# A change to a kernel

A Trainium2 kernel in raw Bass. Each change is traced through the code before it is run; then its result is given, and at the end why.

## The inputs

From the reference program:

~~~python
D_MODEL = 1024
BATCH = 1
SEQ = 128
DEPTH = 1
DEC_BATCH = 1
DEC_SEQ = 2048
PAST_LEN = 128
GRID_W = 64
D_HYENA = 512
D_RET = 512
N_RET_HEADS = 4
RET_HEAD_DIM = D_RET // N_RET_HEADS
RET_CHUNK = 128
SHORT_CONV = 3
FILTER_EMB = 33
FILTER_HIDDEN = 64
N_EXPERTS = 16
EC_CAPACITY_FACTOR = 2
D_EXPERT = 1024
ROPE_BASE = 10000.0
EPS = 1e-6
IN_COLS = 3 * D_HYENA + 4 * D_RET + 2 * D_MODEL
kernel_name = "hybrid_hyena_retention_ec_dit_step"
F32 = jnp.float32
~~~

The reference program's inputs, by name, type and shape:

~~~text
x_prompt: float32 [1, 128, 1024]
x_sample: float32 [1, 2048, 1024]
state_ret_fwd: float32 [1, 1, 4, 128, 128]
state_ret_bwd: float32 [1, 1, 4, 128, 128]
c: float32 [1, 1024]
c_ctx: float32 [1024]
w_mod: float32 [1, 1024, 6144]
b_mod: float32 [1, 6144]
norm1_g: float32 [1, 1024]
w_in: float32 [1, 1024, 5632]
hy_conv_w: float32 [1, 3, 1536]
hy_conv_b: float32 [1, 1536]
hy_f_w1: float32 [1, 33, 64]
hy_f_b1: float32 [1, 64]
hy_f_freq: float32 [1, 64]
hy_f_w2: float32 [1, 64, 64]
hy_f_b2: float32 [1, 64]
hy_f_w3: float32 [1, 64, 1024]
hy_decay: float32 [1, 1024]
hy_bias: float32 [1, 512]
ret_decay_fwd: float32 [1, 4]
ret_decay_bwd: float32 [1, 4]
ret_gn_g: float32 [1, 512]
w_hy_o: float32 [1, 512, 1024]
w_ret_o: float32 [1, 512, 1024]
w_out: float32 [1, 1024, 1024]
norm2_g: float32 [1, 1024]
w_router: float32 [1, 1024, 16]
w_e_gate: float32 [1, 16, 1024, 1024]
w_e_up: float32 [1, 16, 1024, 1024]
w_e_down: float32 [1, 16, 1024, 1024]
norm_f_g: float32 [1024]
~~~

## The kernel

This version passes the check below. Parts that the changes do not touch are left out, as marked.

~~~python
import numpy as np
import concourse.bass as bass
from concourse import mybir
from contextlib import ExitStack
F32 = mybir.dt.float32
I32 = mybir.dt.int32
BF16 = mybir.dt.bfloat16
F32R = mybir.dt.float32r
ALU = mybir.AluOpType
ACT = mybir.ActivationFunctionType
AX = mybir.AxisListType
P = 128
DM = 1024
# ... lines 14 to 16 left out
NT = NLAT + 1
# ... lines 18 to 21 left out
NE, CAP, CCAP = 16, 2 * LAT // 16, 2 * CTX // 16
# ... lines 23 to 27 left out
class Steps:
    def __init__(self, sem, steps):
        self.sem = sem
        self.steps, self.k, self.next = list(steps), len(steps), 0
        assert len(set(self.steps)) == self.k
    def give(self, eng):
        eng.sem_inc(self.sem, 2 * self.k)
# ... lines 35 to 54 left out
def makers(nc, ctx, s, phase):
    sb = lambda n, sh, dt=F32: ctx.enter_context(nc.sbuf_tensor(f"{phase}_{n}", sh, dt))
    pb = lambda n, sh: ctx.enter_context(nc.psum_tensor(f"{phase}_{n}", sh, F32))
    def sem(n):
        s["own"].append(s["stack"].enter_context(nc.semaphore(f"{phase}_{n}")))
        return s["own"][-1]
    return sb, pb, sem, lambda n, steps: Steps(sem(n), steps)
HAD = 16
def had(sp, *sems):
    for each in sems:
        for sem in each if isinstance(each, list) else [each]:
            sp.sem_inc(sem, HAD)
def retire(sp, s):
    for sem in s["last"]:
# ... lines 69 to 71 left out
def constants():
# ... lines 73 to 140 left out
    c["seg"] = np.concatenate([(q[:, None] // 8 == q[None, :] // 8), (q[:, None] // 8 == q[None, :] // 8) &
                               (q[:, None] < q[None, :])], 1)
    c["sel"] = (q[:, None] % 32 == np.arange(2)[None, :])
    c["band"] = (q[:, None] // CCAP == np.arange(8)[None, :])
# ... lines 145 to 150 left out
def phase_filters(nc, d, s):
# ... lines 152 to 157 left out
    with ExitStack() as ctx:
        sb, pb, sem, counted = makers(nc, ctx, s, "filters")
# ... lines 160 to 198 left out
        PR, AR, GR = counted("pe_mod_row", ["row"]), counted("act_mod_row", ["row"]), counted("pool_mod_row", ["row"])
# ... lines 200 to 205 left out
        with nc.Block() as block:
            @block.sync
            def _(sp):
# ... lines 209 to 254 left out
                sp.wait_ge(GR.sem, GR.at(CH - 1, "row"))
# ... lines 256 to 259 left out
                for h in range(2):
                    sp.wait_ge(kst[h], 16 * 4 + HAD)
                sp.wait_ge(outs, 32)
            @block.tensor
            def _(pe):
# ... lines 265 to 280 left out
                def mod_row(t):
                    pe.wait_ge(AM.sem, AM.at(t, "parts"))
                    pe.wait_ge(AR.sem, AR.at(t - 1, "row"))
                    pe.matmul(pmt[0:2, :], sel[:], parts[:, t % 2, :], start=True, stop=True).then_inc(*PR.inc("row"))
# ... lines 285 to 325 left out
                for p in range(NP):
# ... lines 327 to 333 left out
                    if p == COLUMNS_AT:
                        pe.wait_ge(GR.sem, GR.at(3, "row"))
                        pe.wait_ge(AR.sem, AR.at(4, "row"))
# ... lines 337 to 348 left out
            def _(act):
# ... lines 350 to 371 left out
                def spectrum(t):
                    act.wait_ge(PS.sem, PS.at(t, "spec"))
                    if t < N2:
                        act.wait_ge(kst[t // 4 % 2], 16 * (t // 8) + HAD)
                        act.activation(spec[:, t // 4 % 2, t % 4, :], ps[:, t % 2, :], ACT.Copy).then_inc(*AS.inc("spec"))
                    else:
                        act.activation(cspec[:, t - N2, :], ps[:, t % 2, :], ACT.Copy).then_inc(*AS.inc("spec"))
                def mod_parts(t):
                    act.wait_ge(PM.sem, PM.at(t, "parts"))
                    act.wait_ge(PR.sem, PR.at(t - 2, "row"))
                    act.activation(parts[:, t % 2, :], pm, ACT.Copy).then_inc(*AM.inc("parts"))
                def mod_row(t):
                    act.wait_ge(PR.sem, PR.at(t, "row"))
                    act.activation(mrow[:, 512 * t:512 * t + 512], pmt[0:2, :], ACT.Copy).then_inc(*AR.inc("row"))
# ... lines 386 to 481 left out
            def _(g):
                GR.give(g)
                g.wait_ge(lc, 16 * 4)
                for t in range(CH):
                    cut = slice(512 * t, 512 * t + 512)
                    g.wait_ge(AR.sem, AR.at(t, "row"))
                    g.tensor_tensor(mrow[:, cut], mrow[:, cut], bmod[:, cut], ALU.add).then_inc(*GR.inc("row"))
# ... lines 489 to 515 left out
    o["norm_f_g"] = c(x["norm_f_g"].reshape(1, DM))
    o["w_router"] = c(x["w_router"][0].reshape(KT, P, NE).transpose(1, 0, 2))
    gate, up = (x[n][0].reshape(NE, KT, P, KT, P).transpose(0, 3, 2, 1, 4).reshape(NE, KT, P, DM)
                for n in ("w_e_gate", "w_e_up"))
    rows = {"g": gate, "u": up, "d": x["w_e_down"][0].reshape(NE, KT, P, DM)}
    o["w_stream"] = c(np.stack([rows[n[0]][:, int(n[1])] for n in STREAM], 1).reshape(NE * NS, P, DM))
    return o
EARLY = 8
TILE_WORDS = 17 * 512
PIECES = [(n, k) for n in range(4) for k in range(0, KT, 2)]
def persistent(nc, ctx):
    sb = lambda n, sh, dt=F32: ctx.enter_context(nc.sbuf_tensor(n, sh, dt))
    sem = lambda n: ctx.enter_context(nc.semaphore(n))
    s = {
        "own": [], "last": [], "stack": ExitStack(), "last_stack": ExitStack(),
        "ident": sb("ident", [P, P]),
        "lg": sb("log_decays", [P, 8]),
# ... lines 533 to 538 stand in the diff
    }
    base = nc.sbuf_base
    s["w_early"] = nc.alloc_sbuf_tensor_at("w_early", [P, EARLY, 1024], F32, offset=base)
    s["x_early"] = nc.alloc_sbuf_tensor_at("x_early", [P, 2, DM], F32, offset=base + 4 * TILE_WORDS)
    s["rope_early"] = nc.alloc_sbuf_tensor_at("rope_early", [P, 2, 512], F32, offset=base + 4 * (TILE_WORDS + 2 * DM))
    return s
def log_decays_vector(v, lg, raw, tmp, done_a, done_v):
    a, y, w, r, e = (tmp[:, n, :] for n in range(5))
    v.scalar_tensor_tensor(a, raw[:], -1.0, raw[:], ALU.mult, ALU.max).then_inc(done_v, 1)
    v.wait_ge(done_a, 1)
    v.tensor_scalar(w, y, 1.0, None, ALU.add).then_inc(done_v, 1)
    v.wait_ge(done_a, 2)
    v.tensor_scalar(a, w, -1.0, 1e-30, ALU.add, ALU.max).then_inc(done_v, 1)
    v.wait_ge(done_v, 3)
    v.reciprocal(e, a).then_inc(done_v, 1)
    v.wait_ge(done_v, 4)
    v.tensor_tensor(e, e, r, ALU.mult).then_inc(done_v, 1)
# ... lines 556 to 568 left out
def phase_tokens(nc, d, s):
    with ExitStack() as ctx:
        sb, pb, sem, counted = makers(nc, ctx, s, "tokens")
# ... lines 572 to 603 left out
        ldc, lds = sem("ld_c"), sem("ld_state")
        early, ldw = s["w_early"], s["ld_w_early"]
# ... lines 606 to 623 left out
        with nc.Block() as block:
            @block.sync
            def _(sp):
                had(sp, hst, qst, vst, kst, sst)
                sp.dma_start(raw[:], d["ret_decay"].partition_broadcast(P)).then_inc(ldc, 16)
                sp.dma_start(expo[:], d["expo"]).then_inc(ldc, 16)
                sp.dma_start(gn[:], d["ret_gn_g"].partition_broadcast(P)).then_inc(ldc, 16)
# ... lines 631 to 664 left out
                for m in range(EARLY, len(PIECES)):
                    n, k = PIECES[m]
                    sp.wait_ge(w_dve, m - EARLY + 1)
                    sp.dma_start(early[:, m % EARLY].rearrange("p (a b) -> p a b", b=512), d["w_qkvg"][n, :, k:k + 2, :])\
                      .then_inc(ldw[m % EARLY], 16)
                sp.wait_ge(w_dve, len(PIECES))
                sp.dma_start(state[:, 0, :], d["state_f"]).then_inc(lds, 16)
                sp.wait_ge(ldc, 48)
                sp.wait_ge(lds, 16)
# ... lines 674 to 679 left out
                for h in range(2):
                    rounds = (NT + 1 - h) // 2
                    sp.wait_ge(qst[h], 16 * rounds + HAD)
                    sp.wait_ge(vst[h], 32 * rounds + HAD)
                    sp.wait_ge(kst[h], 16 * rounds + HAD)
                    sp.wait_ge(sst[h], 16 * (NLAT // 2) + HAD)
                sp.wait_ge(hst, 16 * NT + HAD)
# ... lines 687 to 741 left out
            def _(act):
# ... lines 743 to 752 left out
                def split(m):
                    n, k = PIECES[m]
                    act.wait_ge(ldw[m % EARLY], 16 * (m // EARLY + 1))
                    act.activation(wh[:, n, k:k + 2].rearrange("p a b -> p (a b)"), early[:, m % EARLY], ACT.Copy)\
# ... lines 757 to 765 left out
                def scale(t, h):
                    act.wait_ge(VF.sem, VF.at(t, "rstd"))
                    act.activation(xn[:], x[:, h, :], ACT.Copy, scale=rstd[:, h:h + 1]).then_inc(*AF.inc("xn"))
                def turned(t, h, cond):
                    act.wait_ge(PF.sem, PF.at(t, "xT"))
                    act.wait_ge(hst, 16 * t + HAD)
# ... lines 772 to 779 left out
                    act.activation(hh[:, h].rearrange("p a b -> p (a b)"), hT[:].rearrange("p a b -> p (a b)"),
                                   ACT.Copy).then_inc(*AF.inc("high"))
# ... lines 782 to 785 left out
                def back_1(t, h, k):
                    act.wait_ge(PB.sem, PB.at(t, "v"))
                    act.wait_ge(vst[h], 32 * k + HAD)
                    act.wait_ge(GB.sem, GB.at(t - 2, "vzb"))
                    act.activation(vs[:, h, :], pq[2][:], ACT.Copy).then_inc(*AB.inc("v"))
# ... lines 791 to 793 left out
                    act.wait_ge(qst[h], 16 * k + HAD)
                    for n, name in enumerate(("qT", "kT")):
                        act.activation(qkT[:, h, n, :], qt[n][:], ACT.Copy).then_inc(*AB.inc(name))
                    act.wait_ge(PB.sem, PB.at(t, "kvb"))
                    act.wait_ge(kst[h], 16 * k + HAD)
                    act.activation(kvb[:, h, :], pq[3][:], ACT.Copy).then_inc(*AB.inc("kvb"))
# ... lines 800 to 827 left out
            def _(v):
# ... lines 829 to 836 left out
                def turned(t, h, cond):
                    v.wait_ge(PF.sem, PF.at(t, "xT"))
                    v.wait_ge(hst, 16 * t + HAD)
# ... lines 840 to 877 left out
                def back_2(t, h, k):
                    v.wait_ge(PB.sem, PB.at(t, "kvf"))
                    context = isinstance(t, int) and t == NLAT
                    if isinstance(t, int) and t == 0:
                        v.wait_ge(lds, 16)
                    if not context:
                        v.wait_ge(sst[1 - h], 16 * (k + h) + HAD)
# ... lines 885 to 903 left out
                v.wait_ge(ldc, 48)
# ... lines 905 to 927 left out
            def _(g):
                GB.give(g)
                g.wait_ge(cs, 4)
                g.wait_ge(ldc, 48)
# ... lines 932 to 950 left out
def phase_hyena_in(nc, d, s):
    GR = N2 // 4
    NB = len(COLUMNS)
    with ExitStack() as ctx:
        sb, pb, sem, counted = makers(nc, ctx, s, "hyin")
# ... lines 956 to 983 left out
        ldc = sem("ld_hyc")
        xst = sem("st_x2")
# ... lines 986 to 1002 left out
        with nc.Block() as block:
            @block.sync
            def _(sp):
                had(sp, xst, cst, ust)
                sp.dma_start(conv[:], d["conv"].rearrange("i p z k -> p i z k")).then_inc(ldc, 16)
                sp.dma_start(f1[:], d["f1u"]).then_inc(ldc, 16)
# ... lines 1009 to 1021 left out
                for i in range(CB):
# ... lines 1023 to 1027 left out
                    if i + 1 < CB:
                        weights(i + 1, 1)
                        sp.wait_ge(VC.sem, VC.at(i, "b2"))
                        sp.dma_start(d["x2"][i], c[:, 0, 1:ZW - 1]).then_inc(xst, 16)
# ... lines 1032 to 1036 left out
                sp.dma_start(d["x2"][CB - 1], c[:, 0, 1:ZW - 1]).then_inc(xst, 16)
                retire(sp, s)
                sp.wait_ge(xst, 16 * CB + HAD)
                sp.wait_ge(cst, 16 * CB + HAD)
                for h in range(2):
                    sp.wait_ge(ust[h], 16 * CB * GR // 2 + HAD)
            @block.tensor
            def _(pe):
                for steps in (PZ, PT, PS):
                    steps.give(pe)
                pe.wait_ge(ldc, 32)
# ... lines 1048 to 1095 left out
            def _(act):
                for steps in (AZ, AS, AW):
                    steps.give(act)
                act.wait_ge(ldc, 32)
                def split(i, m):
# ... lines 1101 to 1103 left out
                    act.activation(wh[:, slot].rearrange("p a b -> p (a b)"), raw[:].rearrange("p a b -> p (a b)"),
                                   ACT.Copy).then_inc(*AW.inc(f"w{m}"))
                def spectrum(i, g):
                    act.wait_ge(PS.sem, PS.at(i, f"S{g}"))
                    act.wait_ge(ust[g % 2], 16 * (i * (GR // 2) + g // 2) + HAD)
                    act.activation(us[:, g % 2].rearrange("p (q r) c -> p r q c", r=2),
                                   ps[:, :, 0:256].rearrange("p r (q c) -> p r q c", c=P), ACT.Copy).then_inc(*AS.inc(f"S{g}"))
                def columns(i, m, b):
# ... lines 1112 to 1116 left out
                    mm = act.activation(z[:, place_of(at):place_of(at) + lat], pz[:, bank(i, m, b), 0:lat], ACT.Copy)
                    if lat < n:
                        mm = act.activation(z[:, place_of(LAT):place_of(LAT) + n - lat], pz[:, bank(i, m, b), lat:n], ACT.Copy)
                    mm.then_inc(*AZ.inc(zs[m][b]))
                split(0, 0)
                for m in range(len(PIECES)):
                    act.wait_ge(hld[m % 4], 16 * (m // 4 + 1))
                    src, at = piece(m)
                    act.activation(at(hh), src, ACT.Copy).then_inc(h_act, 1)
                act.wait_ge(pads, 1)
                for i in range(CB):
                    for m in range(3):
# ... lines 1129 to 1140 left out
                        if m == 0:
                            act.wait_ge(xst, i * 16 + HAD)
# ... lines 1143 to 1151 left out
            def _(v):
                for steps in (VC, VT, VW):
                    steps.give(v)
                v.wait_ge(ldc, 32)
# ... lines 1156 to 1161 left out
                def turned(i, g):
                    if g == GR:
                        v.wait_ge(PT.sem, PT.at(i, "TC"))
                        v.wait_ge(cst, 16 * i + HAD)
# ... lines 1166 to 1212 left out
def phase_middle(nc, d, s):
# ... lines 1214 to 1219 left out
    with ExitStack() as ctx:
        sb, pb, sem, counted = makers(nc, ctx, s, "middle")
# ... lines 1222 to 1256 left out
        on = sb("on", [P, 2, 512])
# ... lines 1258 to 1263 left out
        py, pcr, pcy = bank[:, 0:4, :], bank[:, 0:2, :], bank[:, 4, :]
# ... lines 1265 to 1277 left out
        ldc = sem("ld_c5")
# ... lines 1279 to 1291 left out
        with nc.Block() as block:
            @block.sync
            def _(sp):
# ... lines 1295 to 1330 left out
                sp.dma_start(dist[:].rearrange("p a b -> p (a b)"), d["dist"]).then_inc(ldc, 16)
                sp.dma_start(back_state[:, 0, :], d["state_b"]).then_inc(ldc, 16)
# ... lines 1333 to 1341 left out
                for r in range(ROUNDS):
# ... lines 1343 to 1348 left out
                    if r == DONE:
                        load_x2(0)
                        load_x2(1)
                        for h in range(2):
                            sp.wait_ge(stp[h], 16 * PAIRS // 2 + HAD)
# ... lines 1354 to 1366 left out
                for h in range(2):
                    sp.wait_ge(sty[h], 16 * CB // 2 + HAD)
                    sp.wait_ge(st[h], 16 * ((ROUNDS + 1 - h) // 2) + HAD)
            @block.tensor
            def _(pe):
# ... lines 1372 to 1439 left out
                pe.wait_ge(ldc, 32)
# ... lines 1441 to 1475 left out
            def _(act):
                for steps in (AS, AB, AD, AY):
                    steps.give(act)
                def front(t):
                    act.wait_ge(PS.sem, PS.at(t, "k"))
                    for b in range(2):
                        act.wait_ge(VS.sem, VS.at(t - 2, f"a{b}"))
                        act.activation(kk[:, t % 2, b, :], pk[:, b, :], ACT.Copy).then_inc(*AS.inc(f"k{b}"))
                def back(t):
                    act.wait_ge(stp[t % 2], 16 * (t // 2) + HAD)
                    act.wait_ge(PB.sem, PB.at(t, "q"))
                    act.activation(q[:, t % 2, :], pq[:], ACT.Copy).then_inc(*AB.inc("q"))
# ... lines 1488 to 1494 left out
                def copy(r):
                    h = r % 2
                    act.wait_ge(PY.sem, PY.at(r, "yT"))
                    act.wait_ge(st[h], 16 * (r // 2) + HAD)
                    act.activation(yT[:, h].rearrange("p a b -> p (a b)"), pY[:], ACT.Copy).then_inc(*AY.inc("yT"))
# ... lines 1500 to 1502 left out
                act.wait_ge(ldc, 32)
# ... lines 1504 to 1524 left out
            def _(v):
# ... lines 1526 to 1560 left out
                def hyena(i, groups):
# ... lines 1562 to 1564 left out
                    v.wait_ge(sty[h], 16 * (i // 2) + HAD)
# ... lines 1566 to 1571 left out
                v.wait_ge(ldc, 32)
# ... lines 1573 to 1616 left out
            def _(g):
# ... lines 1618 to 1620 left out
                g.wait_ge(ldc, 32)
# ... lines 1622 to 1643 left out
def phase_merge(nc, d, s):
# ... lines 1645 to 1647 left out
    with ExitStack() as ctx:
        sb, pb, sem, counted = makers(nc, ctx, s, "merge")
# ... lines 1650 to 1665 left out
        py = pb("py6", [P, 2, 2, 512])
# ... lines 1667 to 1681 left out
        with nc.Block() as block:
            @block.sync
            def _(sp):
# ... lines 1685 to 1747 left out
                for h in range(2):
                    sp.wait_ge(st[h], 16 * ROUNDS * HC // 2 + HAD)
# ... lines 1750 to 1779 left out
            def _(act):
                for steps in (AS, AH, AY):
                    steps.give(act)
                def split_h(r, k):
# ... lines 1784 to 1786 left out
                    act.activation(hh[:, 2 * k:2 * k + 2, 0:n], hT[:, k, :, 0:n], ACT.Copy).then_inc(*AH.inc(f"h{k}"))
                def split_y(r, k):
# ... lines 1789 to 1791 left out
                    act.activation(vh[:, 2 * k:2 * k + 2, 0:n], y[:, k % 2, :, 0:n], ACT.Copy).then_inc(*AY.inc(f"y{k}"))
                def split_gates(c, j):
                    act.wait_ge(gld[j], 16 * (c + 1))
                    act.activation(wh[:, c % HC, j].rearrange("p a b -> p (a b)"), raw[:, j].rearrange("p a b -> p (a b)"),
                                   ACT.Copy).then_inc(g_act, 1)
                def split_projections(c):
                    act.wait_ge(wld, 32 * (c + 1))
                    act.activation(yh[:, c % HC].rearrange("p a b c -> p (a b c)"), yraw[:].rearrange("p a b c -> p (a b c)"),
                                   ACT.Copy).then_inc(y_act, 1)
# ... lines 1801 to 1843 left out
            def _(v):
# ... lines 1845 to 1882 left out
                for r in range(ROUNDS):
# ... lines 1884 to 1887 left out
                    for c in range(HC):
# ... lines 1889 to 1900 left out
                        v.wait_ge(AS.sem, AS.at(r, f"gh{c}"))
                        v.wait_ge(PS.sem, PS.at(r, f"yh{c}"))
                        v.wait_ge(st[p], r * 32 + (16 * (c // 2) + HAD))
                        v.tensor_tensor(m[:, p, 0:n], py[:, p, 0, 0:n], gate[:, p, 0, 0:n], ALU.mult)\
                         .then_inc(*VS.inc(f"a{c}"))
                        v.wait_ge(AS.sem, AS.at(r, f"gr{c}"))
                        v.wait_ge(PS.sem, PS.at(r, f"yr{c}"))
                        v.tensor_tensor(part[:, p, 0:n], py[:, p, 1, 0:n], gate[:, p, 1, 0:n], ALU.mult)\
                         .then_inc(*VS.inc(f"b{c}"))
                        v.wait_ge(VS.sem, VS.at(r, f"b{c}"))
                        v.tensor_tensor(m[:, p, 0:n], m[:, p, 0:n], part[:, p, 0:n], ALU.add)\
                         .then_inc(*VS.inc(f"m{c}"))
                    if r == NB - 1:
                        for c in (HC - 2, HC - 1):
                            split_projections(HC + c)
ROW = DM + NE
def phase_out(nc, d, s):
# ... lines 1918 to 1928 stand in the diff
        shift = sb("shift2", [P, 2, DM])
        gn = sb("gn2", [P, DM])
# ... lines 1931 to 1940 stand in the diff
        mx = sb("mx", [P, 2])
        ex = sb("ex", [P, 2, NE])
        sm = sb("sm", [P, 2])
# ... lines 1944 to 1950 stand in the diff
        mld = [sem(f"ld_m{h}") for h in range(2)]
        ld = [sem(f"ld_t{h}") for h in range(2)]
        xst = [sem(f"st_x{h}") for h in range(2)]
        rst = [sem(f"st_row{h}") for h in range(2)]
        cv, cw = sem("consts6"), sem("router_cleared")
        PF = counted("pe_proj", ["o"])
        PB, PQ, PR = counted("pe_turn", ["hT"]), counted("pe_router_parts", ["q"]), counted("pe_router", ["r"])
        AF, VF = counted("act_m", ["high"]), counted("dve_m", ["low"])
        AB, AQ, AR = counted("act_rows", ["sq", "std", "hT"]), counted("act_router_parts", ["q"]), counted("act_router", ["ex"])
        VA, VB = counted("dve_sums", ["t1", "x"]), counted("dve_rows", ["rstd", "h2a", "h2", "hT"])
        VR = counted("dve_router", ["mx", "rs", "aff", "row"])
        def slot(t, h):
            return 2 if isinstance(t, int) and t == NT - 1 else h
        with nc.Block() as block:
            @block.sync
            def _(sp):
                had(sp, xst, rst)
# ... lines 1968 to 1970 left out
                def load_x(t, h, k):
                    sp.wait_ge(VB.sem, VB.at(t - 2, "h2a"))
                    sp.wait_ge(xst[h], 16 * k + HAD)
                    sp.dma_start(x[:, h, :], d["xs"][take(t, 1)]).then_inc(ld[h], 16)
                def stores(t, h, k, more):
# ... lines 1976 to 1979 left out
                    sp.dma_start(d["xacc"][take(at, P), :], x[:, h, :]).then_inc(xst[h], 16)
                    if more:
                        load_x(t + 2, h, k + 1)
                def store_row(t, h):
                    at = t * P if isinstance(t, int) else sp.snap(t * P)
                    sp.wait_ge(VR.sem, VR.at(t, "row"))
                    sp.dma_start(d["h2"][take(at, P), :], row[:, slot(t, h), :]).then_inc(rst[h], 16)
                load(0, 0, 0)
                for j, (c, k) in enumerate(PIECES):
                    sp.dma_start(w[:, k:k + 2, c:c + 512], d["w_out"][:, k:k + 2, c:c + 512]).then_inc(wld[j], 16)
                load(1, 1, P)
                sp.wait_ge(cw, 1)
                sp.dma_start(wr[:, :, 0:NE], d["w_router"]).then_inc(ldw, 16)
                sp.dma_start(fold[:], d["fold"]).then_inc(ldw, 16)
                sp.dma_start(gn[:], d["norm2_g"].partition_broadcast(P)).then_inc(ldw, 16)
                for n in range(2):
                    for dst, col in ((gate, 2), (shift, 3), (scale, 4)):
                        sp.dma_start(dst[:, n, :], d["mod"][n:n + 1, DM * col:DM * col + DM].partition_broadcast(P))\
# ... lines 1998 to 2003 stand in the diff
                        stores(i * 2 + (h + 1), 1 - h, i + h, True)
                        store_row(i * 2 + h, h)
                for t in range(LOOP + 1, NT + 1):
                    if t < NT:
                        stores(t, t % 2, t // 2, t + 2 < NT)
# ... lines 2009 to 2016 stand in the diff
                PB.give(pe)
                PQ.give(pe)
                PR.give(pe)
                def front(t, h, k):
                    pe.wait_ge(AF.sem, AF.at(t, "high"))
                    pe.wait_ge(VF.sem, VF.at(t, "low"))
                    pe.wait_ge(VA.sem, VA.at(t - 2, "t1"))
                    for j in range(2):
                        cols = slice(512 * j, 512 * j + 512)
                        for q in range(KT):
                            if q % 2 == 0:
                                pe.wait_ge(w_dve, 4 * j + q // 2 + 1)
                            mm = product(pe, po[:, h, cols], (mh[:, h, q, :], ml[:, h, q, :]), (wh[:, q, cols], wl[:, q, cols]),
                                         q == 0, q == KT - 1)
                    mm.then_inc(*PF.inc("o"))
                def turn(t, h):
# ... lines 2033 to 2035 left out
                    for q in range(KT):
                        mm = pe.transpose(tp[:, P * q:P * q + P], row[:, slot(t, h), P * q:P * q + P], s["ident"][:])
# ... lines 2038 to 2050 left out
                pe.wait_ge(ldw, 16 * 9)
# ... lines 2052 to 2069 left out
            def _(act):
# ... lines 2071 to 2075 left out
                def front(t, h, k):
                    act.wait_ge(mld[h], 16 * (k + 1))
                    act.wait_ge(PF.sem, PF.at(t - 2, "o"))
                    act.activation(mh[:, h].rearrange("p a b -> p (a b)"),
                                   mT[:, h].rearrange("p a b -> p (a b)"), ACT.Copy).then_inc(*AF.inc("high"))
# ... lines 2081 to 2086 left out
                def turned(t, h):
                    act.wait_ge(PB.sem, PB.at(t, "hT"))
                    act.wait_ge(PR.sem, PR.at(t - 2, "r"))
                    act.activation(hT[:, h, 0:4].rearrange("p a b -> p (a b)"), tp[:, 0:512], ACT.Copy)\
                       .then_inc(*AB.inc("hT"))
                def parts(t, h):
                    act.wait_ge(PQ.sem, PQ.at(t, "q"))
                    act.activation(part[:, h, :], pr[:, h, P:2 * P], ACT.Copy).then_inc(*AQ.inc("q"))
# ... lines 2095 to 2099 left out
                for j, (c, k) in enumerate(PIECES):
                    act.wait_ge(wld[j], 16)
                    act.activation(wh[:, k:k + 2, c:c + 512], w[:, k:k + 2, c:c + 512], ACT.Copy).then_inc(w_act, 1)
                front(1, 1, 0)
                norm(0, 0)
                front(2, 0, 1)
                turned(0, 0)
                with act.Fori(0, LOOP // 2, 1) as i:
                    for h in range(2):
                        norm(i * 2 + (h + 1), 1 - h)
                        front(i * 2 + (h + 3), 1 - h, i + h + 1)
                        parts(i * 2 + h, h)
                        turned(i * 2 + (h + 1), 1 - h)
                        router(i * 2 + h, h)
                norm(NT - 2, 1)
                parts(NT - 3, 0)
                turned(NT - 2, 1)
                norm(NT - 1, 0)
                parts(NT - 2, 1)
                router(NT - 3, 0)
                router(NT - 2, 1)
# ... lines 2121 to 2126 stand in the diff
                VB.give(v)
                v.memset(wr[:], 0.0).then_inc(cw, 1)
                v.memset(eps[:], EPS).then_inc(cv, 1)
                def front(t, h):
                    v.wait_ge(AF.sem, AF.at(t, "high"))
                    v.tensor_tensor(ml[:, h].rearrange("p a b -> p (a b)"), mT[:, h].rearrange("p a b -> p (a b)"), mh[:, h].rearrange("p a b -> p (a b)").bitcast(F32),
                                    ALU.subtract).then_inc(*VF.inc("low"))
                VF.give(v)
                VR.give(v)
                front(0, 0)
                for j, (c, k) in enumerate(PIECES):
                    v.wait_ge(w_act, j + 1)
                    v.tensor_tensor(wl[:, k:k + 2, c:c + 512], w[:, k:k + 2, c:c + 512],
                                    wh[:, k:k + 2, c:c + 512].bitcast(F32), ALU.subtract).then_inc(w_dve, 1)
                front(1, 1)
                v.wait_ge(ldw, 16 * 9)
                v.scalar_tensor_tensor(scale[:], scale[:], 1.0, gn[:].unsqueeze(1).broadcast_to([P, 2, DM]),
# ... lines 2144 to 2151 left out
                def norm(t, h, k, n):
                    v.wait_ge(AB.sem, AB.at(t, "std"))
                    v.reciprocal(ssq[:, h:h + 1], ssq[:, h:h + 1]).then_inc(*VB.inc("rstd"))
                    if slot(t, h) < 2:
                        v.wait_ge(rst[h], 16 * k + HAD)
                    v.wait_ge(VB.sem, VB.at(t, "rstd"))
                    v.scalar_tensor_tensor(row[:, slot(t, h), 0:DM], x[:, h, :], ssq[:, h:h + 1], scale[:, n, :],
                                           ALU.mult, ALU.mult).then_inc(*VB.inc("h2a"))
                    v.wait_ge(VB.sem, VB.at(t, "h2a"))
                    v.tensor_tensor(row[:, slot(t, h), 0:DM], row[:, slot(t, h), 0:DM], shift[:, n, :], ALU.add).then_inc(*VB.inc("h2"))
# ... lines 2162 to 2168 left out
                def router(t, h):
# ... lines 2170 to 2175 left out
                    v.tensor_scalar(row[:, slot(t, h), DM:ROW], ex[:, h, :], sm[:, h:h + 1], None, ALU.mult)\
                     .then_inc(*VR.inc("row"))
# ... lines 2178 to 2211 left out
    return ("d", int(name[1])) if name[0] == "d" else ("gu", 2 * int(name[1]) + (name[0] == "u"))
def named(kind, n):
    return f"d{n}" if kind == "d" else f"{'gu'[n % 2]}{n // 2}"
COUNT = {"gu": 2 * KT, "d": KT}
def phase_experts(nc, d, s):
    DIGITS = 15
    with ExitStack() as ctx:
        sb, pb, sem, counted = makers(nc, ctx, s, "experts")
        raw = {kind: sb(f"w_raw_{kind}", [P, STAGES[kind], DM]) for kind in STAGES}
        wh = {kind: sb(f"w_high_{kind}", [P, RINGS[kind], DM], F32R) for kind in RINGS}
        wl = {kind: sb(f"w_low_{kind}", [P, RINGS[kind], DM], F32R) for kind in RINGS}
        caps = sb("caps", [P, 2])
        lay = sb("pos_slot", [P, 5, P])
        pos, slot = lay[:, 0:3, :], lay[:, 3:5, :].rearrange("p a b -> p (a b)")
        thr = sb("thr", [P, 2], I32)
        cand = sb("cand", [P, 2, 3], I32)
        bit = sb("bit", [P, 2, 3], I32)
# ... lines 2229 to 2239 stand in the diff
        below = sb("below", [P, NLAT, CAP], BF16)
        below_c = sb("below_c", [P, CCAP], BF16)
        ones = sb("ones", [P, 1], BF16)
        ids = sb("ids", [P, 2, 3], I32)
        sids = sb("sids", [P, 2, 3], I32)
        vals = sb("vals", [P, 2, 3])
        xs = sb("xg", [P, 3, ROW])
        xh = sb("xT_high", [P, 2, KT, SLOTS], F32R)
        xl = sb("xT_low", [P, 2, KT, SLOTS], F32R)
        act_g = sb("act_g", [P, SLOTS])
        full = sb("full", [P, 2, CAP])
        full_c = sb("full_context", [P, KT, CCAP])
        hh = sb("hid_high", [P, 2, CAP], F32R)
        hl = sb("hid_low", [P, 2, CAP], F32R)
        warm = sb("silu_first", [P, 1])
        ye = sb("ye", [P, 3, DM])
        gf = sb("gf", [P, DM])
        spot = sb("final_spot", [P, DM])
        junk = lay[:].rearrange("p a b -> p (a b)").bitcast(BF16)[:, 0:DM]
        rms = sb("final_rms", [P, NT + 3])
        eps = sb("final_eps", [P, 1])
        cid = sb("final_cid", [P, 1], I32)
        arr, prob, over, tie, scan = (ye[:].rearrange("p a b -> p (a b)")[:, 3 * P * n:3 * P * n + 3 * P]
# ... lines 2263 to 2269 stand in the diff
        pr, pi, pn = bank[:, 2:4, :], bank[:, 7, SLOTS:SLOTS + 8], bank[:, 6, 0:3]
# ... lines 2271 to 2277 stand in the diff
        pc = sem("pool_spare")
        CG, CP = counted("pool_gather", ["carry"]), counted("pool_add", ["before", "added"])
        spare = sb("spare9", [P, 4])
# ... lines 2281 to 2287 stand in the diff
        Q1 = counted("pe_route", ["prob", "above", "ahead", "slots", "pos"])
        PW = counted("pe_stream", STREAM + ["context"])
        PI = counted("pe_ids", ["ids"])
        PX = counted("pe_xT", [f"x{k}" for k in range(KT)])
        P0, A0, V0 = (counted(f"{n}_xT_first", [f"g{n}" for n in range(len(GROUPS))]) for n in ("pe", "act", "dve"))
        PD = counted("pe_dn", [f"d{n}" for n in range(4)])
        AW, VW = counted("act_high", STREAM), counted("dve_low", STREAM)
        AG = counted("act_g", [f"g{f}" for f in range(KT)])
        AX, VX = (counted(f"{n}_xT", [f"x{k}" for k in range(KT)]) for n in ("act", "dve"))
        VG = counted("dve_hid", [f"{n}{f}" for f in range(KT) for n in "mcl"])
        AH = counted("act_hid", [f"h{f}" for f in range(KT)])
        AC = counted("act_ctx", [f"c{j}" for j in range(4)])
        VM = counted("dve_below", [f"m{n}" for n in range(NLAT)] + ["mc"])
        VI = counted("dve_ids", ["i0", "i2"])
        VK = counted("dve_keep", ["s0", "s2", "v0", "v2"])
        VD = counted("dve_dn", [f"d{n}" for n in range(4)] + ["c"])
# ... lines 2304 to 2316 left out
        two = below[:].rearrange("p n c -> p (n c)").bitcast(F32)
        spots = [spot[:], two[:, 0:DM], two[:, DM:2 * DM]] + [xs[:, n, 0:DM] for n in range(3)] +                 [ye[:, n, :] for n in range(3)] + [raw["gu"][:, n, :] for n in range(3)]
        def turn_of(t):
            return SPOT[:t].count(SPOT[t])
        SQUARES = {2: (0, 2), 3: (2, 5), 4: (5, 8), 5: (8, 11), 6: (11, 14), 7: (14, NT)}
        SCALED = {3: 0, 5: 1, 6: 2, 7: 3}
        def final(e):
            return isinstance(e, int) and e == LAST
        def tile_out(t):
            return d["y_sample"][t * P:t * P + P, :] if t < NLAT else d["y_prompt"]
        def experts(eng, body):
            for e in range(NE):
                body(e, e % 2, e // 2, e + 1 < NE, e + 2 < NE)
        def ahead(e, at):
            return (e, at) if at < NS else (e + 1, at - NS)
        def back(e, kind, n):
            return (e, named(kind, n)) if n >= 0 else (e - 1, named(kind, n + COUNT[kind]))
# ... lines 2334 to 2341 stand in the diff
                    sp.dma_start(gate2[:, n, :], d["mod"][n:n + 1, 5 * DM:6 * DM].partition_broadcast(P)).then_inc(ldc, 16)
                sp.dma_start(gf[:], d["norm_f_g"].partition_broadcast(P)).then_inc(ldf, 16)
                def loads(e):
                    for at, name in enumerate(STREAM):
                        kind, n = place(name)
                        j = n % STAGES[kind]
                        r, freed = back(e, kind, n - STAGES[kind])
                        sp.wait_ge(VW.sem, VW.at(r, freed))
                        if kind == "d":
                            sp.wait_ge(PW.sem, PW.at(r, "context"))
                        sp.dma_start(raw[kind][:, j:j + 1, :], d["w_stream"][take(e * NS + at, 1)].rearrange("e p c -> p e c"))\
                          .then_inc(rld[kind][j], 16)
                retire(sp, s)
                with sp.Fori(0, NE, 1) as e:
                    loads(e)
                sp.wait_ge(PW.sem, PW.at(NE - 1, "context"))
            @block.tensor
            def _(pe):
                for steps in (PW, PI, PX, PD, P0):
                    steps.give(pe)
                pe.sem_inc(PX.sem, KT)
                for steps in (QB, QC, Q1):
                    steps.give(pe)
                pe.wait_ge(R0.sem, R0.at(0, "as"))
# ... lines 2366 to 2372 stand in the diff
                        mm = pe.matmul(pn, seg_b[:, 0:P], reach[:, :, t], start=(t == 0), stop=(t == CCAP - 1))
                    mm.then_inc(*QC.inc("sum"))
                    pe.wait_ge(RB.sem, RB.at(i, "count"))
                    pe.matmul(pi[:, 0:3], seg_b[:, 0:P], cnt[:], start=True, stop=True).then_inc(*QB.inc("sum"))
                for name, ready, half, src in (("above", "gc", 0, cnt[:, 0:2]), ("ahead", "e1", 1, ends[:]), ("slots", "f1", 1, ends[:])):
                    pe.wait_ge(R1.sem, R1.at(0, ready))
                    pe.matmul(pi[:, 0:2], seg_b[:, P * half:P * half + P], src, start=True, stop=True)\
                      .then_inc(*Q1.inc(name))
                pe.wait_ge(R1.sem, R1.at(0, "q1"))
                for n in range(3):
                    mm = pe.transpose(pr[:, 1, P * n:P * n + P], scan[:, n, :], s["ident"][:])
                mm.then_inc(*Q1.inc("pos"))
                pe.wait_ge(R1.sem, R1.at(0, "ones"))
                def index(e):
                    pe.wait_ge(VM.sem, VM.at(e, "mc"))
                    pe.wait_ge(VI.sem, VI.at(e - 1, "i2"))
                    for half in range(2):
# ... lines 2390 to 2470 left out
            def _(act):
# ... lines 2472 to 2474 left out
                act.sem_inc(AX.sem, KT)
                for steps in (AH, AW, AC, AF):
                    steps.give(act)
                def split(e, at):
# ... lines 2479 to 2483 left out
                    act.activation(wh[kind][:, n % RINGS[kind], :], raw[kind][:, r, :], ACT.Copy).then_inc(*AW.inc(name))
# ... lines 2485 to 2488 left out
                            yield r, to
                def turned(e, h, q, src):
                    act.wait_ge(PX.sem, PX.at(e, f"x{q}"))
                    act.activation(xh[:, h, q, :], src[:, 0:SLOTS], ACT.Copy).then_inc(*AX.inc(f"x{q}"))
                def squares(t0, t1):
                    for t in range(t0, t1):
                        act.wait_ge(xld[SPOT[t]], 16 * (turn_of(t) + 1))
                        if t:
                            act.wait_ge(AF.sem, AF.at(0, f"sq{t - 1}"))
                        act.activation(junk[:], spots[SPOT[t]], ACT.Square, scale=DM ** -0.5, accum_out=rms[:, t:t + 1])\
                           .then_inc(*AF.inc(f"sq{t}"))
                        for b, (t0, t1) in enumerate(BATCHES):
                            if t == t1 - 1:
                                roots(b)
                def roots(b):
                    t0, t1 = BATCHES[b]
# ... lines 2505 to 2512 stand in the diff
                    act.wait_ge(P0.sem, P0.at(0, f"g{n}"))
                    act.activation(xh[:, 0, :, at:at + m], first(n), ACT.Copy).then_inc(*A0.inc(f"g{n}"))
                def body(e, h, k, one, two):
                    act.activation(warm[:], s["ident"][:, 0:1], ACT.Silu)
                    for f in range(KT):
                        todo = list(splits(e, f, one))
                        for r, to in todo[0:2]:
                            split(r, to)
                        act.wait_ge(PW.sem, PW.at(e, f"g{f}"))
                        act.wait_ge(VG.sem, VG.at(e, f"c{f - 1}") if f else VG.at(e - 1, f"c{KT - 1}"))
                        act.activation(act_g[:], pg[:, 0:SLOTS], ACT.Silu).then_inc(*AG.inc(f"g{f}"))
                        if one and f >= KT // 2:
                            if f == KT // 2:
                                act.wait_ge(PW.sem, PW.at(e - 1, f"u{KT - 1}"))
                            turned(e + 1, 1 - h, 2 * f - KT, px)
                        for r, to in todo[2:3]:
# ... lines 2529 to 2531 left out
                        act.activation(hh[:, f % 2, :], full[:, f % 2, :], ACT.Copy).then_inc(*AH.inc(f"h{f}"))
# ... lines 2533 to 2541 left out
                    for c in range(4):
                        act.activation(ye[0:CCAP, 2, CUT * c:CUT * c + CUT], pcx[32 * c:32 * c + CCAP, 0:CUT], ACT.Copy)\
                           .then_inc(*AC.inc(f"c{c}"))
                    if final(e):
                        for n, (at, m) in enumerate(GROUPS):
                            act.wait_ge(VF.sem, VF.at(0, f"s{n}"))
                            act.wait_ge(AF.sem, AF.at(0, f"r{n - 1}" if n else "std3"))
                            act.activation(junk[0:m, :], ye[0:m, n, :], ACT.Square, scale=DM ** -0.5,
# ... lines 2550 to 2554 left out
            def _(v):
                for steps in (VG, VM, VI, VX, VK, VD, VW, VF, V0):
                    steps.give(v)
                v.sem_inc(VX.sem, KT)
# ... lines 2559 to 2568 left out
                v.wait_ge(ldb, 16)
                v.tensor_tensor(spread.rearrange("p (e g) -> p e g", g=8), s["aff"][:, NLAT, :].unsqueeze(2).broadcast_to([P, NE, 8]),
                                band[:].unsqueeze(1).broadcast_to([P, NE, 8]), ALU.mult).then_inc(*R0.inc("as"))
# ... lines 2572 to 2607 left out
                v.wait_ge(ldc, 64)
# ... lines 2609 to 2712 left out
                def body(e, h, k, one, two):
# ... lines 2714 to 2755 left out
                    for n in range(4):
# ... lines 2757 to 2760 left out
                        v.scalar_tensor_tensor(ye[:, g, 512 * c:512 * c + 512], pd[:, n, :], vals[:, h, g:g + 1],
# ... lines 2762 to 2764 left out
                    v.scalar_tensor_tensor(ye[0:CCAP, 2, :], ye[0:CCAP, 2, :],
                                           vals[0:CCAP, h, 2:3], gate2[0:CCAP, 1, :], ALU.mult, ALU.mult)\
                     .then_inc(*VD.inc("c"))
                    if final(e):
                        v.wait_ge(mine, 48)
                        for n, (at, m) in enumerate(GROUPS):
                            v.wait_ge(VD.sem, VD.at(e, ("d1", "d3", "c")[n]))
                            v.tensor_tensor(ye[0:m, n, :], ye[0:m, n, :], xs[0:m, n, 0:DM], ALU.add).then_inc(*VF.inc(f"s{n}"))
# ... lines 2773 to 2775 left out
                        for n, (at, m) in enumerate(GROUPS):
                            v.scalar_tensor_tensor(ye[0:m, n, :], ye[0:m, n, :], rms[0:m, NT + n:NT + n + 1], gf[0:m, :],
# ... lines 2778 to 2780 left out
            def _(g):
# ... lines 2782 to 2791 left out
                    mm.then_inc(*PB.inc("reach"))
                CG.give(g)
                CP.give(g)
                def carry(steps, name, column):
                    g.tensor_tensor(spare[:, column:column + 1], spare[:, 0:1], spare[:, 0:1], ALU.add)\
                     .then_inc(*steps.inc(name))
                def gather(e, h):
                    g.wait_ge(VI.sem, VI.at(e, "i2"))
                    if e > 1:
                        g.wait_ge(PX.sem, PX.at(e - 1, f"x{KT - 1}"))
                    elif e:
                        g.wait_ge(P0.sem, P0.at(0, "g2"))
                    g.wait_ge(VK.sem, VK.at(e - 1, "v2"))
                    g.wait_ge(CG.sem, CG.at(e - 1, "carry"))
                    carry(CG, "carry", 1)
                    for n, (at, m) in enumerate(GROUPS):
# ... lines 2808 to 2813 stand in the diff
                def store_final(t):
                    g.wait_ge(VF.sem, VF.at(0, f"y{t}"))
                    g.dma_start(tile_out(t), spots[SPOT[t]]).then_inc(yst[SPOT[t]], 16)
                def finish(h):
                    for t in range(9):
                        load_final(t)
                    for t in range(0, 5):
                        store_final(t)
                    for t in range(9, 14):
                        g.wait_ge(yst[SPOT[t]], 16)
                        load_final(t)
                    for t in range(5, 9):
                        store_final(t)
                    g.wait_ge(VW.sem, VW.at(LAST, f"g{KT - 1}"))
                    for t in range(14, NT):
                        load_final(t)
# ... lines 2830 to 2839 left out
                    for n, (at, m) in enumerate(GROUPS):
                        g.wait_ge(VF.sem, VF.at(0, f"o{n}"))
                        g.indirect_dma_start(d["y_sample"] if n < 2 else d["y_prompt"],
                                             bass.IndirectOffsetOnAxis(ap=sids[:, h, n:n + 1] if n < 2 else cid[0:m, :], axis=0),
                                             ye[0:m, n, :], None).then_inc(rowst, 16)
                    g.wait_ge(rowst, 48)
                def body(e, h, k, one, two):
# ... lines 2847 to 2854 left out
                    for n, (at, m) in enumerate(GROUPS):
                        g.indirect_dma_start(d["xacc"], bass.IndirectOffsetOnAxis(ap=sids[0:m, h, n:n + 1], axis=0),
                                             ye[0:m, n, :], None, compute_op=ALU.add).then_inc(sc[h], 16)
# ... lines 2858 to 2862 left out
SCRATCH = {
# ... lines 2864 to 2866 left out
    "yhy": (P, CB, TOK), "yret": (P, CB, TOK), "merged": (P, KT, TOK), "xacc": (TOK, DM), "h2": (TOK, ROW),
# ... lines 2868 to 2893 left out
~~~

## The check

Each version is built for the chip and then run in the instruction-level simulator with its race detector on. The run must end, and the outputs must be finite and agree with the reference within bounds. A version can fail by a data race, a semaphore race, a deadlock, NaN or inf, wrong values, a read of memory that it has not written, or a refusal by the build. The simulator fills memory that was never written with NaN and refuses most reads of bytes that still belong to an earlier tile.

## Change 1, to the kernel above

~~~diff
--- before.py
+++ after.py
@@ -533,6 +533,10 @@
         "scale1": sb("scale1", [P, KT, 2]),
         "shift1": sb("shift1", [P, KT, 2]),
         "aff": sb("aff", [P, NT, NE]),
+        "band": sb("band", [P, 8]),
+        "seg": sb("seg", [P, 2 * P], BF16),
+        "ld_band": sem("ld_band"),
+        "open": [],
         "ld_w_early": [sem(f"ld_w_early{m}") for m in range(EARLY)],
         "ld_x_early": [sem(f"ld_x_early{h}") for h in range(2)],
         "ld_rope_early": [sem(f"ld_rope_early{h}") for h in range(2)],
@@ -1918,11 +1922,14 @@
     LOOP = NLAT - 2
     with ExitStack() as ctx:
         sb, pb, sem, counted = makers(nc, ctx, s, "out")
+        row = sb("row", [P, 3, ROW])
+        x = sb("x6", [P, 2, DM])
         wh = sb("w_out_high", [P, KT, DM], F32R)
         wl = sb("w_out_low", [P, KT, DM], F32R)
         w = sb("w_out", [P, KT, DM])
         wr = sb("w_router", [P, KT, 32])
         fold = sb("fold", [P, NE])
+        seg = sb("seg_f32", [P, 2 * P])
         part = sb("router_parts", [P, 2, P])
         gate = sb("gate1", [P, 2, DM])
         scale = sb("scale2", [P, 2, DM])
@@ -1931,10 +1938,8 @@
         mh = sb("mT_high", [P, 2, KT, P], F32R)
         ml = sb("mT_low", [P, 2, KT, P], F32R)
         mT = sb("mT", [P, 2, KT, P])
-        x = sb("x6", [P, 2, DM])
         t1 = sb("t1", [P, DM])
         junk = sb("junk6", [P, DM])
-        row = sb("row", [P, 3, ROW])
         hT = sb("h2T", [P, 2, KT, P])
         ssq = sb("ssq6", [P, 2])
         eps = sb("eps6", [P, 1])
@@ -1944,7 +1949,7 @@
         po = pb("po", [P, 2, DM])
         tp = pb("tp6", [P, DM])
         pr = pb("pr", [P, 2, 512])
-        ldw = sem("ld_w6")
+        ldw, lds = sem("ld_w6"), sem("ld_seg")
         PIECES = [(512 * j, k) for j in range(2) for k in range(0, KT, 2)]
         wld = [sem(f"ld_wout{j}") for j in range(len(PIECES))]
         w_act, w_dve = sem("w_high_ready"), sem("w_split")
@@ -1998,6 +2003,8 @@
                           .then_inc(ldw, 16)
                 load_x(0, 0, 0)
                 load_x(1, 1, 0)
+                sp.dma_start(s["band"][:], d["band"]).then_inc(s["ld_band"], 16)
+                sp.dma_start(seg[:], d["seg"]).then_inc(lds, 16)
                 stores(0, 0, 0, True)
                 with sp.Fori(0, LOOP // 2, 1) as i:
                     for h in range(2):
@@ -2009,8 +2016,8 @@
                     store_row(t - 1, (t - 1) % 2)
                 retire(sp, s)
                 for h in range(2):
-                    sp.wait_ge(xst[h], 16 * ((NT + 1 - h) // 2) + HAD)
-                    sp.wait_ge(rst[h], 16 * ((NT + 1 - h) // 2) + HAD)
+                    s["open"].append((xst[h], 16 * ((NT + 1 - h) // 2) + HAD))
+                    s["open"].append((rst[h], 16 * ((NT + 1 - h) // 2) + HAD))
             @block.tensor
             def _(pe):
                 PF.give(pe)
@@ -2121,6 +2128,8 @@
                 turned(NT - 1, 0)
                 parts(NT - 1, 0)
                 router(NT - 1, 0)
+                act.wait_ge(lds, 16)
+                act.activation(s["seg"][:], seg[:], ACT.Copy)
             @block.vector
             def _(v):
                 VA.give(v)
@@ -2229,11 +2238,10 @@
         rest = sb("rest", [P, 2, 3], I32)
         cnt = sb("cnt", [P, 3], BF16)
         reach = sb("reach", [P, 3, CCAP], BF16)
-        seg_b = sb("seg_bf16", [P, 2 * P], BF16)
         met = sb("met", [P, 2, 3])
         digit = sb("digit", [P, 2])
         step = sb("step", [P, 2], I32)
-        band = sb("band", [P, 8])
+        band, seg_b = s["band"], s["seg"]
         few = sb("few", [P, CCAP])
         need = sb("need", [P, 2])
         ends = sb("ends", [P, 2], BF16)
@@ -2263,7 +2271,6 @@
                                       .rearrange("p (a b) -> p a b", b=P) for n in range(5))
         spread = ye[:].rearrange("p a b -> p (a b)")[:, 17 * P:18 * P]
         passing = [ye[:].rearrange("p a b -> p (a b)")[:, w:w + 2 * P] for w in (18 * P, 20 * P, 22 * P)]
-        seg = ye[:].rearrange("p a b -> p (a b)")[:, 15 * P:17 * P]
         gate2 = sb("gate2", [P, 2, DM])
         bank = pb("bank9", [P, 8, 512])
         pg, pu, pd, pcx, px = bank[:, 0, :], bank[:, 1, :], bank[:, 2:6, :], bank[:, 6, :], bank[:, 7, :]
@@ -2271,7 +2278,8 @@
         def first(n):
             at, m = GROUPS[n]
             return bank[:, 2 * n:2 * n + 2, :].rearrange("p a b -> p (a b)")[:, 0:KT * m].rearrange("p (k c) -> p k c", c=m)
-        ldc, ldb, lds = sem("ld_c9"), sem("ld_band"), sem("ld_seg")
+        ldc, stored = sem("ld_c9"), sem("stored_by_out")
+        ldb = s["ld_band"]
         rld = {kind: [sem(f"ld_raw_{kind}{j}") for j in range(STAGES[kind])] for kind in STAGES}
         ga, g0 = sem("gather"), [sem(f"gather_first{n}") for n in range(len(GROUPS))]
         sc = [sem(f"added{h}") for h in range(2)]
@@ -2281,7 +2289,6 @@
         R0 = counted("dve_arrange", ["zero", "a0", "a1", "ac", "as", "prob", "few", "thr", "bit"])
         RB = counted("dve_bits", ["count", "bit", "next", "mc", "ml", "step", "cand", "thr"])
         PB = counted("pool_bits", ["reach"])
-        seg_ready = sem("seg_bf16_ready")
         R1 = counted("dve_slots", ["gl", "gc", "need", "tl", "tc", "s0", "s1", "e0", "e1", "lim", "k0", "k1",
                                           "sel", "p0", "p1", "f0", "f1", "off", "q0", "q1", "pos", "ones"])
         QB, QC = counted("pe_bits", ["sum"]), counted("pe_bits_context", ["sum"])
@@ -2334,8 +2341,9 @@
         with nc.Block() as block:
             @block.sync
             def _(sp):
-                sp.dma_start(band[:], d["band"]).then_inc(ldb, 16)
-                sp.dma_start(seg, d["seg"]).then_inc(lds, 16)
+                for each, value in s["open"]:
+                    sp.wait_ge(each, value)
+                sp.sem_inc(stored, 1)
                 for dst, src in ((caps[:], d["caps"]), (slot[:], d["slot"])):
                     sp.dma_start(dst, src).then_inc(ldc, 16)
                 for n in range(2):
@@ -2366,7 +2374,6 @@
                 for n in range(3):
                     pe.transpose(pr[:, 0, P * n:P * n + P], arr[:, n, :], s["ident"][:])
                 pe.transpose(pr[:, 0, 3 * P:4 * P], spread, s["ident"][:]).then_inc(*Q1.inc("prob"))
-                pe.wait_ge(seg_ready, 1)
                 for i in range(DIGITS):
                     pe.wait_ge(PB.sem, PB.at(i, "reach"))
                     for t in range(CCAP):
@@ -2505,8 +2512,6 @@
                     act.wait_ge(AF.sem, AF.at(0, f"sq{t1 - 1}"))
                     act.wait_ge(VF.sem, VF.at(0, "eps"))
                     act.activation(rms[:, t0:t1], rms[:, t0:t1], ACT.Sqrt, bias=eps[:]).then_inc(*AF.inc(f"std{b}"))
-                act.wait_ge(lds, 16)
-                act.activation(seg_b[:], seg, ACT.Copy).then_inc(seg_ready, 1)
                 for at in range(LEAD):
                     split(0, at)
                 for n, (at, m) in enumerate(GROUPS):
@@ -2808,6 +2813,7 @@
                         g.indirect_dma_start(xs[0:m, n, :], None, d["h2"],
                                              bass.IndirectOffsetOnAxis(ap=ids[0:m, h, n:n + 1], axis=0))\
                          .then_inc(ga if e else g0[n], 16)
+                g.wait_ge(stored, 1)
                 gather(0, 0)
                 def load_final(t):
                     g.dma_start(spots[SPOT[t]], d["xacc"][t * P:t * P + P, :]).then_inc(xld[SPOT[t]], 16)
~~~

### Trace

1. The hunks, in order.
 - persistent: adds `band` [P,8] fp32 (32 B), `seg` [P,256] BF16 (512 B), a semaphore `ld_band` and a list `open`.
 - phase_out allocation: `row` and `x` move to the front; `seg_f32` (1024 B) and semaphore `lds` are new.
 - phase_out sync: loads `s["band"]` (+16 on `s["ld_band"]`) and `seg` (+16 on `lds`).
 - phase_out end: the waits on `xst[h]` and `rst[h]` become entries in `s["open"]`.
 - phase_out ACT: waits for `lds`, then converts `seg` into `s["seg"]`.
 - phase_experts: `band`, `seg_b` and `ldb` now alias the persistent objects; the `ye` view `seg`, `lds` and `seg_ready` go; `stored` arrives.
 - experts sync: waits on the open list, then `sp.sem_inc(stored, 1)`; the two loads go.
 - experts PE: loses the `seg_ready` wait. ACT: loses the conversion. Pool: gains `g.wait_ge(stored, 1)` before `gather(0, 0)`.

2. Are the deferred values reachable? NT = 17. Stores of x happen at t = 0..16, each +16 on `xst[t % 2]`. Half 0 gets t = 0, 2, ..., 16: nine, so 144 + 16 = 160; half 1 gets eight, 128 + 16 = 144. The formula gives 16*9+16 = 160 and 16*8+16 = 144. Rows: `store_row` runs for tiles 0..16 with the same halves, and tile 16 lives in slot 2 but increments `rst[0]`, so 160 and 144 again. The waits ask for exactly the totals.

3. Can a deferred wait meet a cleared or recycled semaphore? `xst` and `rst` are entered on `s["stack"]` and recorded in `own`, not on the phase's own `ctx`. The semaphores of a phase are cleared by `retire` in the following phase, over `s["last"]`. In experts the only `retire(sp, s)` stands after the open waits on the same sync queue. The clearing lines themselves are omitted, but both are sync instructions in program order and the waits have full counts, so no DMA increment is pending at the clear. No other engine in the printed experts code waits on these two. Closed.

4. What do the pending DMAs read at the phase change? `row` is 3*1040*4 = 12480 B, `x` is 8192 B: the first 20672 B after the persistent base. Question: does experts write there before the DMAs finish? Its first allocations are `w_raw_gu` (at least three stages, since `spots` uses three, 12288 B), then `w_raw_d`, then `w_high_*`. The stage counts are not printed. With one d stage, raw ends at 16384 and the rest falls in `w_high_gu`; with three or more, it is all raw. Both kinds must be checked.
 - raw: written by `loads(e)` on sync, after `for each, value in s["open"]: sp.wait_ge(each, value)`.
 - wh: written by ACT `split`, which copies from raw; the copy must follow the `rld` arrival, and that DMA follows the sync waits.
 The small tensors written early by DVE and Pool (`cnt`, `reach`, `ye` views) come after all raw, high and low rings. So the early writes lie above 20672 B, unless the rings were tiny; RINGS is at least one slot of 4096 B per kind, high and low, so with STAGES at least 3+1 the sum is at least 32768 B. Closed by allocation order.

5. DRAM: the stores write `xacc` and `h2`. Who reads first? `gather(0, 0)` reads `h2` on Pool, with `g.wait_ge(stored, 1)` directly ahead. `stored` is incremented once by sync, after all four waits, and full counts mean the data landed. Accumulating scatters into `xacc` and `load_final` are issued on the same Pool queue after that wait. The printed sync code reads only constants, `mod` and weights, so neither buffer is touched from there.

6. Can `stored` cause a hang? Sync waits only for stores already issued in the previous block, then increments. Nothing in the chain needs Pool. The value 1 is met by one increment. No cycle.

7. `s["band"]`: written by the DMA in phase_out, +16 on a persistent semaphore not in `own`, so `retire` does not touch it. DVE in experts does `v.wait_ge(ldb, 16)` before `band[:]` is read. One DMA, one value of 16: full completion.

8. `s["seg"]`: the load comes into a fresh fp32 [P,256] buffer with `d["seg"]`, formerly loaded into an fp32 view of the same 256 columns. ACT waits `lds` 16, its only DMA. An ACT copy fp32 to BF16 in SBUF is the same operation as before, and 0/1 values are exact. Was that SBUF free when the DMA wrote? Merge's sync waits its `st` counts before ending, and no printed early load targets it.

9. The conversion carries no increment, and PE reads `seg_b` in the next block with no wait. Does anything order them? The ACT instruction is the last in its block; the Trainium skill's page on PSUM says a sequencer-only increment is no completion signal while a drain waits for idle. So the question is whether the end of `nc.Block()` joins completed work. The deferral also relies on that boundary for nothing but engine work. Before PE's first `seg_b` use it passes `R0.at(0,"as")`, the transposes and `QC`/`PB` steps, which are DVE and Pool chains, not ACT ones. Thus the block's end is the sole edge. SBUF is recycled between phases at these boundaries: the `ye` region and others are rewritten with no semaphore from the old phase, so the boundary must join engines. How exactly it drains is not printed. This is the residual risk.

10. Other names: experts code that used `seg` in `ye` is only the removed sync load and the removed ACT line; columns 15P..17P of `ye` lose a writer and gain nothing. In phase_out, `lds` and `seg` do not shadow anything printed. Persistent names `band` and `seg` lack a phase prefix, while phase tensors have one; no clash.

11. Space: out: 20672 + 98304 (wh, wl, w) + 2112 + 24576 + 4096 + 24576 + 8192 + 8192 + about 156 + 1024 = about 191900 B, plus small persistents of a few KiB, under about 208 KiB. Experts trades 544 B for 544 B. Other phases grow by 544 B, and their totals cannot be formed. `base` moves by 544, and the early tensors are placed relative to it. Semaphores: one more persistent, one more in out, two fewer net in experts in its own set.

12. Weighing: counts are exact, the memory under pending DMAs is written only behind the sync waits, and DRAM readers sit behind `stored`. The riskiest new access is PE's unguarded read of `s["seg"]`, closed by the boundary between the two `nc.Block()` bodies; next is unseen space in other phases. The forecast is a pass.

Verdict before the run: it passes the check (chance of passing: 82 in 100).

### Result

The version passed the check. It also gave the right result on a Trainium2 chip.

## Why change 1 passed

A near version failed with a data race:

~~~text
RaceCondition: Single-core race (core 0)
WRITE(experts_ye) without proper synchronization with prior op READ(out_row) that updates out_st_row0 to 160, but this WRITE only waited on out_st_row0 >= 128 since its last clear or decrement (14 increments before that are not counted). The prior op is SDMA packets on HWDGE queue of SP (qSPDynamicHW) engines 0,1,2,3,4,5,6,7,8,9,10,11,12,13,14,15 (#734 on engine 0).
[cut]
~~~

From that version to this one:

~~~diff
--- before.py
+++ after.py
@@ -1923,4 +1923,6 @@
     with ExitStack() as ctx:
         sb, pb, sem, counted = makers(nc, ctx, s, "out")
+        row = sb("row", [P, 3, ROW])
+        x = sb("x6", [P, 2, DM])
         wh = sb("w_out_high", [P, KT, DM], F32R)
         wl = sb("w_out_low", [P, KT, DM], F32R)
@@ -1937,8 +1939,6 @@
         ml = sb("mT_low", [P, 2, KT, P], F32R)
         mT = sb("mT", [P, 2, KT, P])
-        x = sb("x6", [P, 2, DM])
         t1 = sb("t1", [P, DM])
         junk = sb("junk6", [P, DM])
-        row = sb("row", [P, 3, ROW])
         hT = sb("h2T", [P, 2, KT, P])
         ssq = sb("ssq6", [P, 2])
~~~

The easiest place to break was the memory under the output stores still in flight. `phase_out` no longer waits for its last `xst` and `rst` stores; the waits go into `s["open"]`, which only the sync engine of `phase_experts` runs. Other engines start at once there, for instance DVE writing `spread`, a view of `ye`.

The near version kept `row` after `junk`, deep in the phase. The message shows the cost: a WRITE to `experts_ye` against the store's READ of `out_row`, which brings `out_st_row0` to 160, while the writer's side had seen only 128. That matches `v.wait_ge(rst[h], 16 * k + HAD)` in `norm` with k = 7. Nothing covered the last store, from slot 2.

Here `row` and `x` are allocated first, 12480 + 8192 = 20672 B. In experts the rings come first: `w_raw_*`, then `w_high_*`. The raw loads stand behind the open waits on sync, and the high copies take raw data. `ye` lies above. In DRAM, `g.wait_ge(stored, 1)` covers the gather from `h2` and the later Pool accesses to `xacc`.

The rule, from the message and the code: an SBUF range that a DMA still reads may be rewritten by another engine only once that DMA is known to have finished reading, here by a wait for that DMA's full count.

The trace in hindsight. The forecast was right. Step 4 decided it: it placed the in-flight sources at the base and found only rings over them. Its counts hold: 20672 B, and at least 32768 B of rings. Step 9 has one false phrase: "`QC`/`PB` steps, which are DVE and Pool chains"; `QC` is `counted("pe_bits_context", ["sum"])`, which PE increments itself. Step 4 also rested on `STAGES`, `RINGS` and the `rld` wait in `split`, none printed; step 3 on the body of `retire`; step 9 on how a block's end joins the engines; step 11 on unseen totals of other phases. The pass settles, for the checker, the boundary before PE's read of `s["seg"]` and the space; on the chip the result was right in the run made.

To carry over. When a phase's final store waits move into the next phase on one engine, find which tensors of the next phase overlay the stores' source bytes and check that each of their first writers follows those waits, and that DRAM readers do too.
